# A change to a kernel

A Trainium2 kernel in raw Bass. Each change is traced through the code before it is run; then its result is given, and at the end why.

## The inputs

From the reference program:

~~~python
D_MODEL = 1024
BATCH = 1
SEQ = 512
DEPTH = 2
N_A_LAYERS = DEPTH // 2
N_B_LAYERS = DEPTH - N_A_LAYERS
M_EXPAND = 2
M_D_INNER = M_EXPAND * D_MODEL
M_HEADDIM = 64
M_HEADS = M_D_INNER // M_HEADDIM
M_GROUPS = 4
M_D_STATE = 128
M_D_CONV = 4
M_CHUNK = 128
M_CONV_DIM = M_D_INNER + 2 * M_GROUPS * M_D_STATE
M_IN_DIM = 2 * M_D_INNER + 2 * M_GROUPS * M_D_STATE + M_HEADS
SB_HEAD_DIM = 64
SB_HEADS = D_MODEL // SB_HEAD_DIM
SB_WIDTH = SB_HEADS * SB_HEAD_DIM
SB_BLOCK = 128
EPS = 1e-6
DEPTH_2 = 1
CHUNK = 64
PLE_DIM = 256
A_HEADS = 4
A_DK = 128
A_DV = 128
A_WIDTH = A_HEADS * A_DV
B_HEADS = 8
B_HD = 64
B_WIDTH = B_HEADS * B_HD
B_LEFT_CHUNKS = 8
B_BAND = (B_LEFT_CHUNKS + 1) * CHUNK
MAX_REL = 128
N_REL = 2 * MAX_REL + 1
D_FF = ((8 * D_MODEL // 3 + 255) // 256) * 256
IN_SIZES = (A_HEADS * A_DK, A_HEADS * A_DK, A_WIDTH, A_WIDTH,
            B_WIDTH, B_WIDTH, B_WIDTH,
            D_MODEL, D_MODEL)
D_IN = sum(IN_SIZES)
_drawn_inputs = setup_inputs
def setup_inputs(seed=0):
    out = dict(first_inputs(seed))
    for name, value in second_inputs(seed + 1).items():
        if name != "x":
            out[name + "_2"] = value
    return out
def setup_inputs(seed=0):
    import zlib
    import numpy as np
    out = dict(_drawn_inputs(seed))
    spreads = {}
    factors = {'ada_b': 4.221,
     'm_conv_b': 8.0,
     'm_d': 2.723,
     'm_norm_g': 3.727,
     'kv_ada_b': 8.0,
     'kv_norm_g': 7.299,
     'norm_mix_g_2': 7.525,
     'hgrn_onorm_g_2': 8.0,
     'attn_qnorm_g_2': 8.0,
     'attn_knorm_g_2': 8.0,
     'attn_rel_bias_2': 6.792,
     'norm_ffn_g_2': 7.11,
     'norm_ple_g_2': 64.0,
     'p_2': 3.873,
     'w_ple_gate_2': 5.779,
     'w_ple_proj_2': 3.864}
    for name, (base, spread) in spreads.items():
        noise = np.random.default_rng([zlib.crc32(name.encode()), seed]).standard_normal(out[name].shape)
        drawn = base * np.exp(spread * noise) if base else spread * noise
        out[name] = __import__('jax').numpy.asarray(drawn.astype(out[name].dtype))
    for name, factor in factors.items():
        out[name] = (out[name] * factor).astype(out[name].dtype)
    return out
~~~

## The kernel

This version passes the check below. Parts that the changes do not touch are left out, as marked.

~~~python
from contextlib import ExitStack
import numpy as np
import concourse.bass as bass
from concourse import mybir
F32 = mybir.dt.float32
F32R = mybir.dt.float32r
U8 = mybir.dt.uint8
ALU = mybir.AluOpType
ACT = mybir.ActivationFunctionType
AX = mybir.AxisListType.X
S = 512
D = 1024
EPS = 1e-6
DFF = 2816
NB = D // 128
# ... lines 16 to 58 left out
VEC = [("c", 8), ("ada_b", 48), ("norm_g", 16), ("conv_w", 96), ("conv_b", 24), ("m_d", 16),
# ... lines 60 to 68 left out
VOFF, VLEN = offsets(VEC)
COFF, CLEN = offsets(CON)
class Later(list):
    pass
class Queue:
    def __init__(self, name, sem):
        self.name, self.sem, self.n, self.items, self.seen = name, sem, 0, [], {}
        self.held = []
    def wait(self, *after):
        for t in after:
            if t is None:
                continue
            if isinstance(t, Later) and not t:
                self.holder.flush()
                assert t
            if isinstance(t, list):
                self.wait(*t)
                continue
            sem, value = t
            if self.seen.get(id(sem), 0) < value:
                self.seen[id(sem)] = value
                self.items.append((None, sem, value))
    def do(self, fn, *after):
        self.wait(*after)
        self.n += 1
        self.items.append((fn, self.sem, 1))
        return (self.sem, self.n)
    def many(self, fns, *after):
        self.wait(*after)
        for fn in fns[:-1]:
            self.items.append((fn, None, 0))
        self.n += 1
        self.items.append((fns[-1], self.sem, 1))
        return (self.sem, self.n)
    def quiet(self, fn, *after):
        self.wait(*after)
        self.items.append((fn, None, 0))
    def later(self, fn, *after):
        mark = Later()
        self.flush()
        self.held.append((mark, fn, after))
        return mark
    def flush(self):
        while self.held:
            mark, fn, after = self.held.pop(0)
            mark.append(self.do(fn, *after))
    def last(self):
        self.flush()
        return (self.sem, self.n) if self.n else None
    def dma(self, fn, sem, count, *after):
        self.wait(*after)
        self.items.append((fn, sem, 16))
        return (sem, 16 * count)
    def play(self, eng):
        for fn, sem, value in self.items:
            if fn is None:
                eng.wait_ge(sem, value)
            else:
                i = fn(eng)
                if sem is not None:
                    i.then_inc(sem, value)
class Slot:
    def __init__(self, ap):
        self.ap, self.rel = ap, []
    def take(self):
        r, self.rel = self.rel, []
        return r
class Ring:
    def __init__(self, slots):
        self.slots, self.i = slots, -1
    def next(self):
        self.i += 1
        return self.slots[self.i % len(self.slots)]
def program(nc, wstream, astream, vec, con, masks, xT, pT, rbx, out, scratch, pscr):
    ctx = ExitStack()
    with ctx:
        sbt = lambda n, shape, dt=F32, c=ctx: c.enter_context(nc.sbuf_tensor(n, shape, dt))
        sem = lambda n: ctx.enter_context(nc.semaphore(n))
        PE, V, A, G, SP = (Queue(n, sem("s_" + n)) for n in ("pe", "dve", "act", "pool", "sp"))
# ... lines 148 to 154 left out
        HH = sbt("HH", [128, NB, S], F32R)
        HL = sbt("HL", [128, NB, S], F32R)
        cv = sbt("cv", [128, VLEN])
        cc = sbt("cc", [128, CLEN])
        mk = sbt("mk", [128, 7, 128], U8)
        ada = sbt("ada", [128, 64])
        G1 = sbt("G1", [128, 32])
        cact = sbt("cact", [128, 8])
        SQ = sbt("SQ", [128, S])
        R = sbt("R", [128, S])
        tmpr = Ring([Slot(sbt(f"tmp{i}", [128, S])) for i in range(3)])
        banks = [ctx.enter_context(nc.psum_tensor(f"bank{i}", [128, S], F32)) for i in range(8)]
        dense = Ring([Slot(b) for b in banks[:3]])
        aux = [Slot(b) for b in banks[3:]]
        vcol = lambda name: cv[:, VOFF[name][0]:VOFF[name][0] + VOFF[name][1]]
        ccol = lambda name: cc[:, COFF[name][0]:COFF[name][0] + COFF[name][1]]
# ... lines 171 to 185 stand in the diff
            starts.append(at)
            at += 128 * chunk_words(spec)
        s_raw = [sem(f"s_raw{i}") for i in range(RAW)]
# ... lines 189 to 191 left out
        loaded, split = {}, {}
        def emit_dma(upto):
            while st["dma"] <= min(upto, len(plan) - 1):
# ... lines 195 to 197 left out
                src = wstream[starts[i]:starts[i] + 128 * n].rearrange("(p n) -> p n", p=128)
# ... lines 199 to 218 left out
        def use(kind):
            i = st["use"]
            assert plan[i][0] == kind, (plan[i], kind)
            st["use"] += 1
            emit_split(i)
# ... lines 224 to 243 stand in the diff
                o = VOFF["kv_ada_b"][0] + 2 * (i - 12)
            else:
                o = VOFF["ada_b"][0] + 24 + 2 * (i - 20)
            return 2 * i, cv[:, o:o + 2]
        ada_at = {"use": 0, "load": 0}
        ada_ready = {}
        def ada_load(slot, s, count, *after):
# ... lines 251 to 262 stand in the diff
            kb = plan[i][1][2]
            wh = whi[:, b, 0:kb * ncols].rearrange("p (k n) -> p k n", k=kb)
            wl = wlo[:, b, 0:kb * ncols].rearrange("p (k n) -> p k n", k=kb)
            fns = []
            for k in range(kb):
                for m, (w, x) in enumerate(((wh, hh), (wh, hl), (wl, hh))):
                    wa, xa = w[:, k, n0:n1], x[:, kb0 + k, t0:t1]
                    l, r = (xa, wa) if token_major else (wa, xa)
# ... lines 271 to 276 stand in the diff
                    next(gen)
            except StopIteration as stop:
                return stop.value
        def gblocks(i, js, ncols, h, ht, bks, first=True, last=True, kb0=0):
            PE.wait(split[i][1], split[i][2], *[b.take() for b in bks] if first else [])
            fns = [mm3(i, kb0, 128 * j, 128 * j + 128, ncols, h, b.ap[:, :], 0, S, first, last, False)
                   for j, b in zip(js, bks)]
            kb = plan[i][1][2]
            for k in range(kb):
                PE.wait(ht[kb0 + k])
                for n in range(len(js)):
                    for m in range(3):
                        if (k, n, m) == (kb - 1, len(js) - 1, 2):
                            t = PE.do(fns[n][3 * k + m])
                        else:
                            PE.quiet(fns[n][3 * k + m])
                if k < kb - 1:
                    yield
            w_rel[split[i][0]] = [t]
            return t
        def gblock(i, j, ncols, h, ht, bank, first=True, last=True, kb0=0):
            return (yield from gblocks(i, (j,), ncols, h, ht, (bank,), first, last, kb0))
        def blocks(*args, **more):
            return run(gblocks(*args, **more))
        def block(*args, **more):
            return run(gblock(*args, **more))
        def block_tok(i, tb, ncols, h, ht, bank, half, first):
            fns = mm3(i, 0, 0, ncols, ncols, h, bank.ap[:, 256 * half:256 * half + ncols],
                      128 * tb, 128 * tb + 128, True, True, True)
            t = PE.many(fns, split[i][1], split[i][2], ht, bank.take() if first else None)
            w_rel[split[i][0]] = [t]
            return t
        class SumSq:
            def __init__(self, n, acc=None, onesm=None):
                self.n, self.k, self.onesm = n, 0, ones if onesm is None else onesm
                self.acc, self.t, self.free = SQ if acc is None else acc, None, None
            def add(self, src, after, scale=None):
                k, self.k = self.k, self.k + 1
                sc = 1.0 if scale is None else scale
                if k == 0 and self.n > 1:
                    self.t = A.do(lambda e: e.activation(self.acc[:, :], src, ACT.Square, scale=sc), after, PE.last())
                    return
                q = tmpr.next()
                t = A.do(lambda e: e.activation(q.ap[:, :], src, ACT.Square, scale=sc), after, q.take())
                if k < self.n - 1:
                    self.t = G.do(lambda e: e.tensor_tensor(self.acc[:, :], self.acc[:, :], q.ap[:, :], ALU.add), t, self.t)
                    q.rel = [self.t]
                else:
                    self.q, self.tq = q, t
            def sum(self, bank):
                assert self.k == self.n
                free = bank.take()
                if self.n > 1:
                    PE.do(lambda e: e.matmul(bank.ap[:, :], self.onesm, self.acc[:, :], start=True, stop=False),
                          self.t, t_con, free)
                t = PE.do(lambda e: e.matmul(bank.ap[:, :], self.onesm, self.q.ap[:, :], start=(self.n == 1), stop=True),
                          self.tq, t_con, free)
                self.q.rel = [t]
                return t
        def rsqrt(bank, count, dst, after, free):
            t = A.do(lambda e: e.activation(dst, bank.ap[:, :], ACT.Ln, scale=1.0 / count, bias=eps_ap), after,
                     t_eps, free)
            bank.rel = [t]
# ... lines 340 to 348 stand in the diff
                if shift is None:
                    th = A.do(lambda e, q=q, k=k: e.activation(HH[:, k, :], q.ap[:, :], ACT.Copy), t, hfree)
                    tl = (G.do if k % 2 else V.later)(lambda e, q=q, k=k: e.tensor_tensor(
                        HL[:, k, :], q.ap[:, :], HH[:, k, :].bitcast(F32), ALU.subtract), t, th, hfree)
                else:
                    th = A.do(lambda e, q=q, k=k: e.activation(
                        HH[:, k, :], q.ap[:, :], ACT.Identity, bias=shift[:, k:k + 1]), t, hfree)
                    tl = V.later(lambda e, q=q, k=k: e.scalar_tensor_tensor(
                        HL[:, k, :], q.ap[:, :], shift[:, k:k + 1], HH[:, k, :].bitcast(F32),
                        ALU.add, ALU.subtract), t, th, hfree)
                q.rel = [th, tl]
                out_t.append([th, tl])
            return out_t
        def fence(*queues):
            marks = [q.last() for q in (PE, V, A, G)]
            for q in queues or (V, A, G):
                q.wait(*[m for m in marks if m])
            return marks
        def gain(dst, g, scale, t):
            return V.do(lambda e: e.scalar_tensor_tensor(dst, scale, 1.0, g, ALU.add, ALU.mult), t, t_vec)
# ... lines 369 to 373 left out
        t_c = V.do(lambda e: e.tensor_tensor(cact[:, :], sg[:, :], vcol("c"), ALU.mult), t, t_vec)
# ... lines 375 to 377 left out
        for n in range(8):
            ada_load(Slot(psb(f"A{n}", [128, 2048])[:, :]), sem(f"s_a{n}"), 1)
# ... lines 380 to 392 stand in the diff
        psb = lambda n, shape, dt=F32: sbt(n, shape, dt, ph)
        Y = psb("Y", [128, 16, S])
        XS = [psb(f"XS{i}", [128, 4, S]) for i in range(2)]
        BC = [psb(f"BC{i}", [128, 2, S]) for i in range(2)]
        AC = [psb(f"AC{i}", [128, 8, 128]) for i in range(2)]
        aslot = Slot(psb("aslot", [128, 2048])[:, :])
# ... lines 399 to 404 stand in the diff
        E = psb("E", [128, 8, 128])
        EA = psb("EA", [128, 4, 128])
# ... lines 407 to 412 left out
        U = [Slot(psb(f"U{i}", [128, S + 3])) for i in range(2)]
        cbh = psb("cbh", [128, 24])
        WE = psb("WE", [128, 4, 8])
# ... lines 416 to 421 stand in the diff
        xb, dd, ac = (YT[0:32, :, :].rearrange("p a b -> p (a b)"), EA[0:32, :, :].rearrange("p a b -> p (a b)"),
                      E[0:32, 0:4, :].rearrange("p a b -> p (a b)"))
        dtb, alog = cv[0:32, VOFF["dtb"][0]:VOFF["dtb"][0] + 1], cv[0:32, VOFF["alog"][0]:VOFF["alog"][0] + 1]
        tb_ = V.do(lambda e, bank=bank: e.tensor_scalar(xb, bank.ap[0:32, :], dtb, None, ALU.add), t)
        bank.rel = [tb_]
# ... lines 427 to 437 left out
        s_sc = sem("s_sc")
        t_sc = SP.dma(lambda e: e.dma_start(scratch, ac), s_sc, 1, t_ac)
        bank = dense.next()
        fns = []
        for n, src in ((0, dd), (1, ac)):
# ... lines 443 to 447 left out
        t1 = V.do(lambda e, b=bank: e.tensor_copy(dtk[:, :, :], b.ap[:, 0:128].rearrange("p (c h) -> p c h", c=4)), t)
        t_tk = V.do(lambda e, b=bank: e.tensor_copy(atk[:, :, :], b.ap[:, 128:256].rearrange("p (c h) -> p c h", c=4)), t)
        bank.rel = [t1, t_tk]
        for u in U:
            t_u = V.do(lambda e, u=u: e.memset(u.ap[:, 0:3], 0.0))
# ... lines 453 to 458 stand in the diff
            bank.rel = [tu]
            q = tmpr.next()
            w = lambda j: cv[:, VOFF["conv_w"][0] + 24 * j + blk:VOFF["conv_w"][0] + 24 * j + blk + 1]
# ... lines 462 to 468 left out
            ta = A.do(lambda e: e.activation(h.ap[:, :], q.ap[:, :], ACT.Tanh), t, h.take())
# ... lines 470 to 487 left out
        H = (HH, HL)
# ... lines 489 to 491 left out
        def in_proj(g):
# ... lines 493 to 511 left out
            for c in range(2):
                i = use("z")
                for j in range(2):
                    bank = dense.next()
# ... lines 516 to 524 stand in the diff
        prev = {}
        def ssd(g):
            p = g % 2
            xs, bc = XS[p], BC[p]
            def load(c):
                src = scratch[8 * g:8 * g + 8, 128 * c:128 * c + 128].partition_broadcast(128)
                b = c % 2
                t = SP.dma(lambda e: e.dma_start(AC[b][:, :, :], src), s_ac[b], 2 * g + c // 2 + 1, t_sc, ac_rel[b], t_ac)
                ac_rel[b] = []
                return t
            loads = {0: load(0), 1: load(1)}
            yield
            def prep(c):
# ... lines 538 to 575 left out
                    prev["xw"] = txw
                if c > 0:
# ... lines 578 to 591 stand in the diff
                cs = slice(128 * c, 128 * c + 128)
                bd, bo, bs = aux[2], aux[3], aux[4]
# ... lines 594 to 606 left out
                if c < 3:
# ... lines 608 to 610 left out
                    else:
# ... lines 612 to 614 left out
                        t = V.do(lambda e: e.tensor_tensor(ST[:, :, :], ST[:, :, :], bsv, ALU.add), t, ts)
                    bs.rel = [t]
                    prev["st"] = t
# ... lines 618 to 623 stand in the diff
                    fns.append(lambda e, h=h, q=q, o=o: e.matmul(
                        bd.ap[o:o + 64, 128 * q:128 * q + 128], xd[:, h, :], E[:, h, :], start=True, stop=True))
                td = PE.many(fns, r["m"], r["xd"], bd.take())
# ... lines 627 to 636 left out
                for q in range(4):
                    tt = V.do(lambda e, q=q, yv=yv: e.scalar_tensor_tensor(
                        xs[:, q, cs], xs[:, q, cs], cv[:, VOFF["m_d"][0] + 4 * g + q:VOFF["m_d"][0] + 4 * g + q + 1],
                        yv[:, q, :], ALU.mult, ALU.add), t)
                if c == 0:
# ... lines 642 to 650 stand in the diff
            done = []
# ... lines 652 to 654 left out
            xs_rel[p] = [done[-1]]
# ... lines 656 to 665 stand in the diff
                    Y[:, n, :], Y[:, n, :], cv[:, VOFF["m_norm_g"][0] + n:VOFF["m_norm_g"][0] + n + 1], R[:, :],
                    ALU.mult, ALU.mult), rt)
            ssd_done[g] = done
            yield
        def weave(*gens):
            live = [[g, n, 0] for g, n in gens]
            while live:
                g = min(live, key=lambda x: x[2] / x[1])
                g[2] += 1
                try:
# ... lines 676 to 685 stand in the diff
            return [th, tl]
        xt = [t_x] * NB
# ... lines 688 to 698 left out
        def out_proj(g):
            o = 4 * (g % 2)
            marks = [None] * 8
            for q in range(4):
                marks[o + q] = split_act(Y[:, 4 * g + q, :], HH[:, o + q, :], HL[:, o + q, :], ssd_done[g][q],
                                         h_rel[g % 2], G if q % 2 else V)
            yield
            for i2 in range(2):
                i = use("out")
                for j in range(4):
                    n = 4 * i2 + j
                    bank = dense.next()
                    t = yield from gblock(i, j, 512, H, marks, bank, kb0=o)
                    residual(bank, t, n, 16)
# ... lines 713 to 733 stand in the diff
        ph = ExitStack()
        KT = psb("KT", [128, NB, S])
        VT = psb("VT", [128, 4, D])
        QT = psb("QT", [128, NB, S])
        OZ = psb("OZ", [128, NB, S])
        W = psb("W", [128, 12, S])
        ATr = Ring([Slot(psb(f"AT{i}", [128, 4, 128])) for i in range(3)])
        wslots = [Slot(W[:, 4 * n:4 * n + 4, :].rearrange("p a b -> p (a b)")) for n in range(3)]
# ... lines 742 to 784 stand in the diff
        qt, zt = {}, {}
# ... lines 786 to 790 left out
        def sb_proj():
            for i4 in range(4):
                i = use("q")
                bks = [dense.next(), dense.next()]
# ... lines 795 to 823 left out
        def attend_unit(h, tb):
# ... lines 825 to 828 left out
            tz = PE.do(lambda e: e.matmul(z, QT[o:o + 64, n, 128 * tb:128 * tb + 128], KT[o:o + 64, n, 0:hi],
# ... lines 830 to 846 stand in the diff
            yield
            bt = tbanks.next()
            tt = PE.many([lambda e, s=s: e.transpose(bt.ap[:, 128 * s:128 * s + 128], av[:, 128 * s:128 * s + 128], ident)
# ... lines 850 to 867 left out
        def pipelined(units, depth):
            units = list(units)
            live = []
            k = 0
            while units or live:
                for g in list(live):
                    try:
                        next(g)
                    except StopIteration:
                        live.remove(g)
                if units and len(live) < depth:
                    g = units.pop(0)
# ... lines 880 to 893 stand in the diff
        for n in range(NB):
            marks.append(split_act(OZ[:, n, :], HH[:, n, :], HL[:, n, :], gated[n], hfree, G if n % 2 else V))
        s1, s2 = SumSq(NB), SumSq(NB, acc=R)
        gm = V.do(lambda e: e.tensor_tensor(G1[:, 24:32], vcol("final_g"), vcol("mix_g"), ALU.mult), t_vec)
        for i4 in range(4):
            i = use("so")
            bks = [dense.next(), dense.next()]
# ... lines 901 to 916 left out
        aux[1].rel = [t]
        t = A.do(lambda e: e.activation(r2.ap[:, :], r2.ap[:, :], ACT.Ln, scale=1.0 / D, bias=eps_ap), t)
        t = A.do(lambda e: e.activation(r2.ap[:, :], r2.ap[:, :], ACT.Exp, scale=-0.5), t)
        rt = V.do(lambda e: e.tensor_tensor(R[:, :], r1.ap[:, :], r2.ap[:, :], ALU.mult), t, t2)
        r2.rel = [rt]
        V.wait(gm)
        ht = modulated(G1[:, 24:32], None, PE.last(), xt, rt)
# ... lines 924 to 927 left out
        r1.rel = [xt[NB - 1]]
# ... lines 929 to 931 left out
        OA = psb("OA", [128, 2, 4, S], F32R)
        QB = psb("QB", [128, 4, S])
        KB = psb("KB", [128, 4, S])
# ... lines 935 to 937 left out
        HQ = psb2("HQ", [128, 4, S])
# ... lines 939 to 941 left out
        GG = psb2("GG", [128, 4, S])
# ... lines 943 to 951 left out
        hq, hk, hf, hg, hi_ = {}, {}, {}, {}, []
        for i2 in range(2):
# ... lines 954 to 964 left out
        for i2 in range(2):
# ... lines 966 to 1007 left out
        def grow(m, used, ready):
# ... lines 1009 to 1018 left out
            t1 = V.do(lambda e: e.tensor_tensor(
                q4[:, :, 1, :], q4[:, :, 1, :], tt[:, :, 0].unsqueeze(2).to_broadcast([128, nb, m]), ALU.mult),
                used, ready)
            t2 = V.do(lambda e: e.tensor_tensor(
                k4[:, :, 0, :], k4[:, :, 0, :], tt[:, :, 1].unsqueeze(2).to_broadcast([128, nb, m]), ALU.mult))
            if m == 128:
                return [t1, t2]
# ... lines 1026 to 1042 stand in the diff
                for pr in range(2):
                    bank = dense.next()
                    block_tok(i, 2 * pr, 256, H, ht[:], bank, 0, True)
# ... lines 1046 to 1062 left out
            for dst, marks, gname in ((QB, qbt, "qn"), (KB, kbt, "kn")):
                for i2 in range(2):
                    i = use("in2")
                    for j in range(2):
                        bank = dense.next()
                        t = yield from gblock(i, j, 256, H, ht, bank)
                        n = 2 * i2 + j
# ... lines 1070 to 1076 stand in the diff
                for pr in range(2):
                    bank = dense.next()
                    block_tok(i, 2 * pr, 256, H, ht[:], bank, 0, True)
# ... lines 1080 to 1087 left out
        def hgrn_rest():
# ... lines 1089 to 1091 left out
            for m, pairs in ((128, ((0, 1), (2, 3))), (256, ((0, 2), (1, 2), (0, 3), (1, 3)))):
# ... lines 1093 to 1096 left out
                for s, tb in pairs:
# ... lines 1098 to 1103 left out
                    ta = A.do(lambda e, bank=bank, o=o: e.activation(
# ... lines 1105 to 1108 left out
            for tb in range(4):
                bank = sb2.next()
                fns = []
# ... lines 1112 to 1117 left out
                t = PE.many(fns, V.last(), A.last(), hi_, bank.take())
                ta = A.do(lambda e, bank=bank, tb=tb: e.activation(
                    HQ[:, :, 128 * tb:128 * tb + 128], bank.ap[:, :].rearrange("p (h t) -> p h t", h=4), ACT.Copy), t)
# ... lines 1121 to 1145 stand in the diff
        BW = Ring([Slot(psb2(f"BW{i}", [128, S])) for i in range(2)])
        PS = Ring([Slot(psb2(f"PS{i}", [128, S])) for i in range(3)])
# ... lines 1148 to 1152 left out
        s_bw = [sem("s_bw0"), sem("s_bw1")]
# ... lines 1154 to 1237 left out
        weave((pipelined([band_unit(h, tb) for h in range(8) for tb in range(4)], 4), 36), (chain(gates_a(), branch_a()), 96))
        sgb_free = [None] * 4
        for i2 in range(2):
# ... lines 1241 to 1255 left out
        hfree = PE.last()
        marks = []
# ... lines 1258 to 1262 left out
        for i4 in range(4):
# ... lines 1264 to 1274 left out
        rt = rsqrt(aux[0], D, R[:, :], t, V.last())
        ht = modulated(vcol("ffn_g"), None, PE.last(), xt, rt)
# ... lines 1277 to 1309 left out
        hfree = PE.last()
        pq = [tmpr.next(), tmpr.next()]
        pm = {}
        for k in range(2):
            t = SP.dma(lambda e, k=k: e.dma_start(pq[k].ap[:, :], pT[:, k, :]), sem(f"s_p{k}"), 1, pq[k].take())
# ... lines 1315 to 1317 left out
        for i4 in range(4):
# ... lines 1319 to 1328 left out
        s_pw = [sem(f"s_pw{n}") for n in range(3)]
# ... lines 1330 to 1343 left out
        ht = modulated(vcol("ple_g"), None, PE.last(), xt, rt)
        marks = fence()
# ... lines 1346 to 1348 left out
        ppl = [SP.dma(lambda e, n=n: e.dma_start(PP[:, n, :], pscr[n]), sem(f"s_pl{n}"), 1, marks, ppt) for n in range(8)]
        s_out = sem("s_out")
        for i4 in range(4):
# ... lines 1352 to 1364 left out
        SP.wait((s_out, 128))
# ... lines 1366 to 1385 left out
def constants():
# ... lines 1387 to 1393 left out
    con = np.concatenate([ident, np.ones((128, 128), np.float32), bones, cmask, smask, amask], axis=1)
    masks = np.stack([((s // (2 * m)) == (t // (2 * m))) & ((s // m) % 2 == 0) & ((t // m) % 2 == 1)
                      for m in (1, 2, 4, 8, 16, 32, 64)], axis=1).astype(np.float32).reshape(128, 896)
    return np.ascontiguousarray(con), np.ascontiguousarray(masks)
def kernel(**inputs):
# ... lines 1399 to 1401 left out
    parts = []
    for _, (name, k0, kb, cols) in weight_plan():
# ... lines 1404 to 1407 left out
        w = np.concatenate([w[:, c:c + n] for c, n in cols], axis=1)
        parts.append(w.reshape(kb, 128, -1).transpose(1, 0, 2).reshape(-1))
# ... lines 1410 to 1415 stand in the diff
    first[1, 0:32] = a["m_a_log"][0]
    vec = np.concatenate([
# ... lines 1418 to 1423 left out
    con, masks = constants()
# ... lines 1425 to 1434 left out
    scratch = nc.dram_tensor("scratch", (32, 512), F32, kind="Internal").ap()
# ... lines 1436 to 1439 left out
~~~

## The check

Each version is built for the chip and then run in the instruction-level simulator with its race detector on. The run must end, and the outputs must be finite and agree with the reference within bounds. A version can fail by a data race, a semaphore race, a deadlock, NaN or inf, wrong values, a read of memory that it has not written, or a refusal by the build. The simulator fills memory that was never written with NaN and refuses most reads of bytes that still belong to an earlier tile. The race detector takes semaphore waits and drains, with what follows from them, as order. Queue order serves between TensorE's matmuls and transposes, except in the row-tile case below; on another engine it does not order a compute instruction's write after an earlier compute instruction's read, whatever the distance. It also counts as data races, when nothing orders them, two engines on one PSUM bank and 32-partition quadrant, reads included; two matmuls from different row tiles of one tiling mode into one bank and quadrant; and two Pool instructions in which different Q7 cores both read or both write the same 16 partitions, the cores being counted from each operand's start partition. A wait on an engine's compute instruction covers its earlier compute instructions. Most reads of SBUF or PSUM bytes last written under another tensor's name are refused, padding included.

## Change 1, to the kernel above

~~~diff
--- before.py
+++ after.py
@@ -171,15 +171,10 @@
         ident, ones, bones = ccol("ident"), ccol("ones"), ccol("bones")
         cmask, smask, amask = ccol("cmask"), ccol("smask"), ccol("amask")
         ld = []
-        m0, m1 = tmpr.slots[0], tmpr.slots[1]
-        for n, (dst, src) in enumerate(((cv[:, :], vec), (cc[:, :], con), (m0.ap[:, :], masks[:, 0:512]),
-                                        (m1.ap[:, 0:384], masks[:, 512:896]))):
+        for n, (dst, src) in enumerate(((cv[:, :], vec), (cc[:, :], con))):
             ld.append(A.dma(lambda e, d=dst, s=src: e.dma_start(d, s), sem(f"s_ld{n}"), 1))
         t_x = SP.dma(lambda e: e.dma_start(X[:, :, :], xT), sem("s_ldx"), 1)
         t_vec, t_con = ld[0:2]
-        m0.rel = [V.do(lambda e: e.tensor_copy(mk[:, 0:4, :], m0.ap[:, :].rearrange("p (a b) -> p a b", a=4)), ld[2])]
-        m1.rel = [V.do(lambda e: e.tensor_copy(mk[:, 4:7, :], m1.ap[:, 0:384].rearrange("p (a b) -> p a b", a=3)), ld[3])]
-        t_mk = m1.rel[0]
         plan = weight_plan()
         starts, at = [], 0
         for _, spec in plan:
@@ -224,20 +219,9 @@
             emit_split(i + 1)
             emit_dma(i + 1)
             return i
-        def ada_chunk(slot, loaded, col, bias, bank):
-            w = slot.ap
-            t = V.do(lambda e: e.tensor_scalar(w[:, 0:256], w[:, 0:256], cact[:, 0:1], None, ALU.mult), loaded, t_c)
-            for k in range(1, 8):
-                t = V.do(lambda e, k=k: e.scalar_tensor_tensor(
-                    w[:, 0:256], w[:, 256 * k:256 * k + 256], cact[:, k:k + 1], w[:, 0:256], ALU.mult, ALU.add), t)
-            tm = PE.many([lambda e, j=j: e.matmul(
-                bank.ap[:, j:j + 1], w[:, 128 * j:128 * j + 128], ones[:, 0:1], start=True, stop=True)
-                for j in range(2)], t, t_con, bank.take())
-            slot.rel = [tm]
-            t = V.later(lambda e: e.tensor_tensor(ada[:, col:col + 2], bank.ap[:, 0:2], bias, ALU.add), tm, t_vec)
-            bank.rel = [t]
-            return t
         def next_bias(i):
+            if i < 8:
+                i = i // 2 + (0 if i % 2 else 4)
             if i < 12:
                 o = VOFF["ada_b"][0] + 2 * i
             elif i < 20:
@@ -251,12 +235,29 @@
             i = ada_at["load"]
             ada_at["load"] += 1
             ada_ready[i] = (slot, SP.dma(lambda e: e.dma_start(slot.ap, astream[i]), s, count, slot.take(), *after))
-        def ada_step():
+        def ada_piece(then=None, bank=None):
             i = ada_at["use"]
             ada_at["use"] += 1
-            slot, t = ada_ready.pop(i)
+            slot, loaded = ada_ready.pop(i)
             col, bias = next_bias(i)
-            return ada_chunk(slot, t, col, bias, dense.next())
+            w = slot.ap
+            t = V.do(lambda e: e.tensor_scalar(w[:, 0:256], w[:, 0:256], cact[:, 0:1], None, ALU.mult), loaded, t_c)
+            for k in range(1, 8):
+                t = V.do(lambda e, k=k: e.scalar_tensor_tensor(
+                    w[:, 0:256], w[:, 256 * k:256 * k + 256], cact[:, k:k + 1], w[:, 0:256], ALU.mult, ALU.add), t)
+                if k % 2:
+                    yield
+            yield
+            bank = bank or dense.next()
+            tm = PE.many([lambda e, j=j, bank=bank: e.matmul(
+                bank.ap[:, j:j + 1], w[:, 128 * j:128 * j + 128], ones[:, 0:1], start=True, stop=True)
+                for j in range(2)], t, t_con, bank.take())
+            slot.rel = [tm]
+            yield
+            bank.rel = [V.do(lambda e, bank=bank: e.tensor_tensor(ada[:, col:col + 2], bank.ap[:, 0:2], bias, ALU.add), tm, t_vec)]
+            if then:
+                then()
+            yield
         def mm3(i, kb0, n0, n1, ncols, h, bank_ap, t0, t1, kfirst, klast, token_major):
             b = split[i][0]
             hh, hl = h
@@ -271,6 +272,22 @@
                     fns.append(lambda e, l=l, r=r, o=bank_ap, s=(kfirst and k == 0 and m == 0),
                                z=(klast and k == kb - 1 and m == 2): e.matmul(o, l, r, start=s, stop=z))
             return fns
+        def chain(*gens):
+            for g in gens:
+                yield from g
+        soon_list = []
+        def soon(steps, fn):
+            soon_list.append([steps, fn])
+        def ticking(gen):
+            for _ in gen:
+                for x in list(soon_list):
+                    x[0] -= 1
+                    if x[0] <= 0:
+                        soon_list.remove(x)
+                        x[1]()
+                yield
+            while soon_list:
+                soon_list.pop(0)[1]()
         def run(gen):
             try:
                 while True:
@@ -340,9 +357,9 @@
             return A.do(lambda e: e.activation(dst, dst, ACT.Exp, scale=-0.5), t)
         lnexp = lambda: A.items.append((lambda e: e.preload_act_table_set("natural_log_exp_and_others"), None, 0))
         exptanh = lambda: A.items.append((lambda e: e.preload_act_table_set("exp_and_others"), None, 0))
-        def modulated(gains, shift, hfree, xt, rt):
+        def modulated(gains, shift, hfree, xt, rt, ks=range(NB)):
             out_t = []
-            for k in range(NB):
+            for k in ks:
                 q = tmpr.next()
                 t = V.do(lambda e, q=q, k=k: e.scalar_tensor_tensor(
                     q.ap[:, :], X[:, k, :], gains[:, k:k + 1], R[:, :], ALU.mult, ALU.mult), xt, rt, q.take())
@@ -380,13 +397,42 @@
         ss = SumSq(NB)
         for k in range(NB):
             ss.add(X[:, k, :], t_x)
-        t = ss.sum(aux[0])
-        rt = rsqrt(aux[0], D, R[:, :], t, None)
-        for _ in range(8):
-            t_ada = ada_step()
-        tg = gain(G1[:, 0:8], cv[:, VOFF["norm_g"][0]:VOFF["norm_g"][0] + 8], ada[:, 8:16], t_ada)
-        V.wait(tg)
-        ht = modulated(G1[:, 0:8], ada[:, 0:8], None, t_x, rt)
+        def ada_first(i, bank):
+            slot, loaded = ada_ready.pop(i)
+            ada_at["use"] += 1
+            col, bias = next_bias(i)
+            w = slot.ap
+            fns = [lambda e, j=j, k=k: e.matmul(
+                bank.ap[:, j:j + 1], w[:, 256 * k + 128 * j:256 * k + 128 * j + 128], cact[:, k:k + 1],
+                start=(k == 6), stop=False) for j in range(2) for k in (6, 7)]
+            last = [lambda e, j=j: e.matmul(
+                bank.ap[:, j:j + 1], w[:, 128 * j:128 * j + 128], ones[:, 0:1], start=False, stop=True) for j in range(2)]
+            t = V.do(lambda e: e.tensor_scalar(w[:, 0:256], w[:, 0:256], cact[:, 0:1], None, ALU.mult), loaded, t_c)
+            for k in range(1, 6):
+                t = V.do(lambda e, k=k: e.scalar_tensor_tensor(
+                    w[:, 0:256], w[:, 256 * k:256 * k + 256], cact[:, k:k + 1], w[:, 0:256], ALU.mult, ALU.add), t)
+            PE.wait(loaded, t_c, t_con, bank.take())
+            for j in range(2):
+                PE.quiet(fns[2 * j])
+                PE.quiet(fns[2 * j + 1])
+                tm = PE.do(last[j], t)
+            return bank, tm, col, bias
+        def finish_first(i, parts):
+            for bank, tm, col, bias in parts:
+                t = V.do(lambda e, bias=bias, bank=bank, col=col: e.tensor_tensor(ada[:, col:col + 2], bank.ap[:, 0:2], bias, ALU.add), tm, t_vec)
+                bank.rel = [t]
+            o = VOFF["norm_g"][0] + 2 * i
+            V.wait(gain(G1[:, 2 * i:2 * i + 2], cv[:, o:o + 2], ada[:, 8 + 2 * i:10 + 2 * i], t))
+            return modulated(G1[:, 0:8], ada[:, 0:8], None, t_x, rt, range(2 * i, 2 * i + 2))
+        ht, parts = [], []
+        for i in range(4):
+            parts.append([ada_first(2 * i + n, aux[1 + (2 * i + n) % 4]) for n in range(2)])
+            if i == 0:
+                t = ss.sum(aux[0])
+                rt = rsqrt(aux[0], D, R[:, :], t, None)
+            if i > 0:
+                ht += finish_first(i - 1, parts[i - 1])
+        ht += finish_first(3, parts[3])
         t_fence = fence()
         ph.close()
         ph = ExitStack()
@@ -399,6 +445,8 @@
         s_as = sem("s_as")
         as_n = [0]
         def ada_next(*after):
+            if ada_at["load"] == 20:
+                return
             as_n[0] += 1
             ada_load(aslot, s_as, as_n[0], *after)
         ada_next(t_fence)
@@ -416,6 +464,9 @@
         EL = psb("EL", [128, 4, 8])
         dtk = psb("dtk", [128, 4, 32])
         atk = psb("atk", [128, 4, 32])
+        m0, m1 = tmpr.next(), tmpr.next()
+        t0 = SP.dma(lambda e: e.dma_start(m0.ap[:, :], masks[:, 0:512]), sem("s_m0"), 1, m0.take())
+        t1 = SP.dma(lambda e: e.dma_start(m1.ap[:, 0:384], masks[:, 512:896]), sem("s_m1"), 1, m1.take())
         i = use("dt")
         bank = dense.next()
         t = block(i, 0, 128, (HH, HL), ht, bank)
@@ -453,6 +504,9 @@
             u.rel = [t_u]
         t_cbh = V.do(lambda e: e.tensor_scalar(cbh[:, :], vcol("conv_b"), 0.5, None, ALU.mult), t_vec)
         exptanh()
+        m0.rel = [V.do(lambda e: e.tensor_copy(mk[:, 0:4, :], m0.ap[:, :].rearrange("p (a b) -> p a b", a=4)), t0)]
+        m1.rel = [V.do(lambda e: e.tensor_copy(mk[:, 4:7, :], m1.ap[:, 0:384].rearrange("p (a b) -> p a b", a=3)), t1)]
+        t_mk = m1.rel[0]
         def conv_silu(bank, t, blk, dst, free):
             u = next_u()
             tu = A.do(lambda e: e.activation(u.ap[:, 3:S + 3], bank.ap[:, :], ACT.Copy, scale=0.5), t, u.take())
@@ -516,9 +570,6 @@
                     t = yield from gblock(i, j, 256, H, ht, bank)
                     y_t[g].append(twice_silu(bank, t, Y[:, 4 * g + 2 * c + j, :], None))
                     yield
-            ada_step()
-            ada_next()
-            yield
         s_ac = [sem("s_ac0"), sem("s_ac1")]
         ac_rel = [[], []]
         e_rel = [None]
@@ -578,14 +629,13 @@
                     tea = A.do(lambda e: e.activation(EA[0:64, :, :], AC_[0:64, 0::2, :], ACT.Exp), t_bc, prev.get("ea"))
                     tea = A.do(lambda e: e.activation(EA[64:128, :, :], AC_[64:128, 1::2, :], ACT.Exp), tea)
                     r["ea"] = tea
+                yield
                 tm = V.do(lambda e: e.tensor_tensor(
                     E[:, :, :], E[:, :, :], CB[:, :].unsqueeze(1).to_broadcast([128, 8, 128]), ALU.mult), te, tcb)
                 prev["cb"] = tm
                 r["m"] = tm
                 r["el"] = tel
                 ac_rel[c % 2] = [td, te, tm, tel, tw] + ([tea] if c > 0 else [])
-                if c < 2:
-                    loads[c + 2] = load(c + 2)
                 return r
             def finish(c, r):
                 xd = XD[c % 2]
@@ -618,6 +668,7 @@
                 else:
                     prev["sto"] = to
                 yield
+                yield
                 fns = []
                 for h in range(8):
                     q, o = h // 2, 64 * (h % 2)
@@ -642,9 +693,10 @@
                     bd.rel = [tt]
                 return tt
             for c in range(4):
-                r = prep(c)
+                r = yield from prep(c)
                 yield
-                yield
+                if c in (1, 2):
+                    loads[c + 1] = load(c + 1)
                 tt = yield from finish(c, r)
                 yield
             bc_rel[p] = [PE.last()]
@@ -656,10 +708,17 @@
             ss = SumSq(4)
             for q in range(4):
                 ss.add(Y[:, 4 * g + q, :], done[q])
+                yield
+            yield
+            yield
+            yield
             t = ss.sum(aux[2])
+            yield
+            yield
             lnexp()
             rt = rsqrt(aux[2], 512, R[:, :], t, V.last())
             exptanh()
+            yield
             for q in range(4):
                 n = 4 * g + q
                 done[q] = V.do(lambda e, n=n: e.scalar_tensor_tensor(
@@ -676,10 +735,9 @@
                     next(g[0])
                 except StopIteration:
                     live.remove(g)
-        for _ in in_proj(0):
-            pass
+        weave((in_proj(0), 80), (chain(*[ada_piece(ada_next) for _ in range(2)]), 16))
         for g in range(1, 4):
-            weave((in_proj(g), 81), (ssd(g - 1), 23))
+            weave((in_proj(g), 80), (ssd(g - 1), 38), (chain(*[ada_piece(ada_next) for _ in range(2)]), 16))
         def split_act(src, hi, lo, t, free, eng=None):
             th = A.do(lambda e: e.activation(hi, src, ACT.Copy), t, free)
             tl = (G.do if eng is G else V.later)(lambda e: e.tensor_tensor(lo, src, hi.bitcast(F32), ALU.subtract), t, th, free)
@@ -713,21 +771,9 @@
                     if g == 3:
                         sx.add(X[:, n, :], xt[n])
                     yield
-                if g < 3:
-                    ada_step()
-                    if ada_at["load"] < 20:
-                        ada_next()
-                    if i2 == 1 and g < 2:
-                        ada_step()
-                        ada_next()
-                    yield
             h_rel[g % 2] = PE.last()
-        def chain(*gens):
-            for g in gens:
-                yield from g
-        weave((chain(out_proj(0), out_proj(1)), 70), (ssd(3), 20))
-        for _ in chain(out_proj(2), out_proj(3)):
-            pass
+        weave((chain(out_proj(0), out_proj(1)), 66), (ssd(3), 38), (chain(*[ada_piece(ada_next) for _ in range(2)]), 16))
+        weave((chain(out_proj(2), out_proj(3)), 66), (chain(*[ada_piece(ada_next) for _ in range(2)]), 30))
         lnexp()
         t_fence = fence()
         ph.close()
@@ -742,43 +788,45 @@
         s_w = [sem(f"s_w{n}") for n in range(3)]
         for n in range(3):
             ada_load(wslots[n], s_w[n], 1, t_fence)
-        def ada_more():
-            i = ada_at["use"]
-            ada_step()
-            n = (i - 20) % 3
-            if ada_at["load"] < 32:
-                ada_load(wslots[n], s_w[n], (i - 20) // 3 + 2)
+        def ada_more(count):
+            for _ in range(count):
+                i = ada_at["use"]
+                n = (i - 20) % 3
+                yield from ada_piece(lambda: ada_at["load"] < 32 and ada_load(wslots[n], s_w[n], (i - 20) // 3 + 2), aux[4])
         t = sx.sum(aux[0])
         rt = rsqrt(aux[0], D, R[:, :], t, V.last())
         tg = gain(G1[:, 8:16], vcol("kv_norm_g"), ada[:, 32:40], V.last())
         V.wait(tg)
         ht = modulated(G1[:, 8:16], ada[:, 24:32], PE.last(), xt, rt)
         kt, vt = {}, []
-        for i4 in range(4):
-            i = use("kv")
-            bks = [dense.next(), dense.next()]
-            if i4 == 0:
-                t = blocks(i, (0, 1), 256, H, ht, bks)
-            for j in range(2):
-                bank = bks[j]
-                if i4:
-                    t = block(i, j, 256, H, ht, bank)
-                n = 2 * i4 + j
-                kt[n] = A.do(lambda e, n=n, bank=bank: e.activation(KT[:, n, :], bank.ap[:, :], ACT.Copy), t)
-                bank.rel = [kt[n]]
-            ada_more()
-        for i4 in range(4):
-            i = use("kv")
-            for pr in range(2):
-                bank = dense.next()
-                block_tok(i, 2 * pr, 256, H, ht[:], bank, 0, True)
-                t = block_tok(i, 2 * pr + 1, 256, H, ht[:], bank, 1, False)
-                t = A.do(lambda e, pr=pr, i4=i4, bank=bank: e.activation(
-                    VT[:, 2 * pr:2 * pr + 2, 256 * i4:256 * i4 + 256],
-                    bank.ap[:, :].rearrange("p (a n) -> p a n", a=2), ACT.Copy), t)
-                bank.rel = [t]
-                vt.append(t)
-                ada_more()
+        def kv_proj():
+            for i4 in range(4):
+                i = use("kv")
+                bks = [dense.next(), dense.next()]
+                if i4 == 0:
+                    t = yield from gblocks(i, (0, 1), 256, H, ht, bks)
+                for j in range(2):
+                    bank = bks[j]
+                    if i4:
+                        t = yield from gblock(i, j, 256, H, ht, bank)
+                    n = 2 * i4 + j
+                    kt[n] = A.do(lambda e, n=n, bank=bank: e.activation(KT[:, n, :], bank.ap[:, :], ACT.Copy), t)
+                    bank.rel = [kt[n]]
+                    yield
+            for i4 in range(4):
+                i = use("kv")
+                for pr in range(2):
+                    bank = dense.next()
+                    block_tok(i, 2 * pr, 256, H, ht[:], bank, 0, True)
+                    yield
+                    t = block_tok(i, 2 * pr + 1, 256, H, ht[:], bank, 1, False)
+                    t = A.do(lambda e, pr=pr, i4=i4, bank=bank: e.activation(
+                        VT[:, 2 * pr:2 * pr + 2, 256 * i4:256 * i4 + 256],
+                        bank.ap[:, :].rearrange("p (a n) -> p a n", a=2), ACT.Copy), t)
+                    bank.rel = [t]
+                    vt.append(t)
+                    yield
+        weave((kv_proj(), 76), (ada_more(12), 92))
         tg = gain(G1[:, 16:24], cv[:, VOFF["norm_g"][0] + 8:VOFF["norm_g"][0] + 16], ada[:, 48:56], V.last())
         V.wait(tg)
         ht = modulated(G1[:, 16:24], ada[:, 40:48], PE.last(), xt, rt)
@@ -830,17 +878,21 @@
                                           start=True, stop=True), qt[n], kt[n], bz.take())
             a, zc = aring.next(), zring.next()
             av, zv = a.ap[:, 0:hi], zc.ap[:, 0:hi]
-            tz = A.do(lambda e: e.activation(zv, z, ACT.Copy), tz, zc.take())
+            yield
+            tz = V.do(lambda e: e.tensor_copy(zv, z), tz, zc.take())
             bz.rel = [tz]
             t = V.do(lambda e: e.tensor_scalar(av, zv, 30.0, None, ALU.min), tz, a.take())
+            yield
             t = A.do(lambda e: e.activation(av, av, ACT.Exp), t)
             t = A.do(lambda e: e.activation(av, av, ACT.Ln, bias=1.0), t)
             yield
             t = V.do(lambda e: e.tensor_tensor(av, zv, av, ALU.max), t)
             t = V.do(lambda e: e.tensor_tensor_scan(av[:, ::-1], smask[:, S - hi:S][:, ::-1], av[:, ::-1], 0.0,
                                                     ALU.mult, ALU.add), t)
-            t = V.do(lambda e: e.tensor_tensor(av, zv, av, ALU.subtract), t)
+            yield
+            t = G.do(lambda e: e.tensor_tensor(av, zv, av, ALU.subtract), t)
             zc.rel = [t]
+            yield
             ta = A.do(lambda e: e.activation(av, av, ACT.Exp), t)
             t = G.do(lambda e: e.tensor_tensor(av[:, hi - 128:hi], av[:, hi - 128:hi], amask, ALU.mult), ta)
             yield
@@ -880,14 +932,14 @@
                     live.append(g)
                     next(g)
                 yield
-        aring = Ring([Slot(W[:, n, :]) for n in range(6)])
-        zring = Ring([Slot(W[:, 6 + n, :]) for n in range(6)])
+        aring = Ring([Slot(W[:, n, :]) for n in range(7)])
+        zring = Ring([Slot(W[:, 7 + n, :]) for n in range(5)])
         for q in aring.slots + zring.slots:
             q.rel = [PE.last(), V.last()]
         proj = sb_proj()
         for _ in range(2):
             next(proj)
-        weave((pipelined([attend_unit(h, tb) for h in range(16) for tb in range(4)], 6), 69), (proj, 112))
+        weave((pipelined([attend_unit(h, tb) for h in range(16) for tb in range(4)], 9), 73), (proj, 112))
         exptanh()
         marks = []
         hfree = PE.last()
@@ -1026,17 +1078,20 @@
             t3 = V.do(lambda e: e.tensor_tensor(nxt, tt[:, :, 0], tt[:, :, 1], ALU.mult))
             return [t1, t2, t3]
         qbt, kbt, vbt = {}, {}, []
-        def head_norm(src, n, mark, gname):
+        def head_norm(src, n, marks, gname):
             ss = SumSq(1, onesm=bones)
-            ss.add(src[:, n, :], mark)
+            ss.add(src[:, n, :], marks[n])
             b = aux[2 + n % 2]
-            t = ss.sum(b)
-            r = tmpr.next()
-            rt = rsqrt(b, 64, r.ap[:, :], t, r.take())
-            t = V.do(lambda e: e.scalar_tensor_tensor(src[:, n, :], src[:, n, :], vcol(gname), r.ap[:, :],
-                                                      ALU.mult, ALU.mult), rt, t)
-            r.rel = [t]
-            return t
+            def sums():
+                t = ss.sum(b)
+                def norm():
+                    r = tmpr.next()
+                    rt = rsqrt(b, 64, r.ap[:, :], t, r.take())
+                    marks[n] = V.do(lambda e: e.scalar_tensor_tensor(src[:, n, :], src[:, n, :], vcol(gname), r.ap[:, :],
+                                                                     ALU.mult, ALU.mult), rt, t)
+                    r.rel = [marks[n]]
+                soon(3, norm)
+            soon(4, sums)
         def in2_rest():
             for i2 in range(2):
                 i = use("in2")
@@ -1070,7 +1125,7 @@
                         marks[n] = A.do(lambda e, bank=bank, n=n, dst=dst: e.activation(
                             dst[:, n, :], bank.ap[:, :], ACT.Copy), t)
                         bank.rel = [marks[n]]
-                        marks[n] = head_norm(dst, n, marks[n], gname)
+                        head_norm(dst, n, marks, gname)
                         yield
             for i2 in range(2):
                 i = use("in2")
@@ -1121,25 +1176,32 @@
                 bank.rel = [ta]
                 yield
             lnexp()
-            for h in range(4):
-                b = aux[h % 2]
-                ss = SumSq(1)
-                ss.add(HQ[:, h, :], ta)
-                t = ss.sum(b)
-                r = tmpr.next()
-                rt = rsqrt(b, 128, r.ap[:, :], t, r.take())
-                t = V.do(lambda e, h=h, r=r: e.scalar_tensor_tensor(HQ[:, h, :], HQ[:, h, :], vcol("onorm"), r.ap[:, :],
-                                                                    ALU.mult, ALU.mult), rt)
-                r.rel = [t]
-                t = V.do(lambda e, h=h: e.scalar_tensor_tensor(GG[:, h, :], HQ[:, h, :], 0.5, GG[:, h, :],
-                                                               ALU.mult, ALU.mult), t, hg[h])
-                oat.append(split_act(GG[:, h, :], OA[:, 0, h, :], OA[:, 1, h, :], t, None))
+            sums = []
+            for h in range(6):
+                if h < 4:
+                    ss = SumSq(1)
+                    ss.add(HQ[:, h, :], ta)
+                    sums.append(ss)
+                if 0 < h < 5:
+                    sums[h - 1] = sums[h - 1].sum(aux[(h - 1) % 2])
+                if h > 1:
+                    norm_out(h - 2, sums[h - 2])
                 yield
+                yield
+        def norm_out(h, t):
+            r = tmpr.next()
+            rt = rsqrt(aux[h % 2], 128, r.ap[:, :], t, r.take())
+            t = V.do(lambda e: e.scalar_tensor_tensor(HQ[:, h, :], HQ[:, h, :], vcol("onorm"), r.ap[:, :],
+                                                      ALU.mult, ALU.mult), rt)
+            r.rel = [t]
+            t = V.do(lambda e: e.scalar_tensor_tensor(GG[:, h, :], HQ[:, h, :], 0.5, GG[:, h, :],
+                                                      ALU.mult, ALU.mult), t, hg[h])
+            oat.append(split_act(GG[:, h, :], OA[:, 0, h, :], OA[:, 1, h, :], t, None))
         oat = []
         OFF = [psb2("OFF", [128, 4, 128])] + [
             b[:, 512 * k:512 * k + 512].rearrange("p (h t) -> p h t", h=4)
             for b, k in ((HT[0], 0), (HT[0], 1), (HT[0], 2), (HT[0], 3), (HT[1], 1))]
-        weave((chain(hgrn(), hgrn_rest()), 60), (in2_rest(), 115))
+        weave((chain(hgrn(), hgrn_rest()), 72), (ticking(in2_rest()), 115))
         fence()
         ph2.close()
         ph2 = ExitStack()
@@ -1410,6 +1472,7 @@
     wstream = np.concatenate(parts)
     mod = [a["ada_w"][0], a["kv_ada_w"], a["ada_w"][1]]
     parts = [w.reshape(8, 128, -1, 256).transpose(2, 1, 0, 3).reshape(-1, 128, 2048) for w in mod]
+    parts[0][0:8] = parts[0][[4, 0, 5, 1, 6, 2, 7, 3]]
     astream = np.concatenate(parts)
     first = np.zeros((2, 128), np.float32)
     first[0, 0:32] = a["m_dt_bias"][0]
~~~

### Trace

1. Hunks in order.
   - Load head: mask DMAs on A and the two mk copies are removed; `t_mk` goes with them.
   - `ada_chunk`/`ada_step` become the generator `ada_piece`; `next_bias` permutes chunks 0..7.
   - `chain` is moved up; `soon`/`ticking` are added.
   - `modulated` gains `ks`.
   - `ada_first`/`finish_first` use aux[1..4], slots A0..A7, ada, G1.
   - `ada_next` stops at load 20.
   - Mask DMAs go to SP, into two tmpr slots, with semaphores s_m0 and s_m1, tokens `t0`, `t1`.
   - The mk copies sit after `exptanh()`.
   - ssd: extra yields, `prep` a generator, AC loads moved.
   - Weave weights change; `ada_more` and `kv_proj` are woven, with aux[4].
   - `attend_unit`: z copy moved to V, a subtract moved to G, rings 7 and 5, depth 9.
   - `head_norm` is deferred; `norm_out` is staggered.
   - Host: `parts[0][0:8]` is permuted.

2. Permutation. For i=0 `next_bias` gives 4, so column 8; i=1 gives 0, column 0; i=2 gives 5, column 10; i=7 gives 3, column 6. The host order `[4, 0, 5, 1, 6, 2, 7, 3]` places the same chunks. ada_w[0] has 3072 columns, so 12 chunks, and the fancy index copies before assignment. The two sides agree.

3. `ada_first` accumulation. For j=0 the matmuls are k=6 with start, k=7, then `last[0]`; only then does j=1 start. Does the start for j=1 clear bits for column 0? By the Trainium skill's PSUM page `first_mm` clears bits, not data, over the bank; column 0's group is already complete, so its data stays. V accumulates chunks 0..5 in place in columns 0:256, while PE reads 1536:2048 directly; `last[j]` waits on `t` from V. Loaded data and `cact` are covered by `PE.wait(loaded, t_c, t_con, bank.take())`.

4. aux banks there. i=0 uses aux 1,2; i=1 uses 3,4; i=2 uses 1,2 again, and `finish_first(0, ...)` ran at the end of trip 1 and set `bank.rel = [t]`. i=3 takes 3,4 after `finish_first(1)`. ss.sum uses aux[0] alone. The takes carry the needed waits.

5. `finish_first`: can A read a shift column before it is written? `modulated` has A wait on a V multiply which comes after `V.wait(gain(...))`, and the gain waits on the second ada add. V's progress covers the earlier add, so columns 2i, 2i+1 and 8+2i, 9+2i are ordered. For i=3 the gains are G1[:,6:8], the last pair.

6. Removed block. The copies used to wait on `ld[2]` and `ld[3]`, the tokens of the two mask DMAs. Which tokens do the new copies wait on? The new DMA lines are:
   `t0 = SP.dma(lambda e: e.dma_start(m0.ap[:, :], masks[:, 0:512]), sem("s_m0"), 1, m0.take())`
   `t1 = SP.dma(lambda e: e.dma_start(m1.ap[:, 0:384], masks[:, 512:896]), sem("s_m1"), 1, m1.take())`
   So t0 = (s_m0, 16) and t1 = (s_m1, 16) at this point. The writes wait for previous users through `take()`.

7. Between there and the copies, the unchanged code runs in the same function scope, after the `use("dt")` block:
   `t1 = V.do(lambda e, b=bank: e.tensor_copy(dtk[:, :, :], ...), t)`, followed by `t_tk` and `bank.rel = [t1, t_tk]`.
   This rebinds `t1` to (s_dve, n). The memsets of U and `t_cbh` follow, then `exptanh()`, then
   `m1.rel = [V.do(lambda e: e.tensor_copy(mk[:, 4:7, :], m1.ap[:, 0:384]...), t1)]`.
   The wait evaluated here is s_dve >= n, an earlier Vector instruction, not s_m1 >= 16.

8. Could another wait cover the DMA? s_m1 is created inline by `sem("s_m1")` and its only holder was `t1`; after the rebinding no printed line can name it. The DMA `t_sc` is on SP too, with its own semaphore s_sc, and the Trainium skill's DMA page says DMAs through the same engine or queue are not ordered and only the completion semaphore at its full count shows the data landed. The dt block waits on weights and `ht`, and `t` comes from PE. The left-out lines in between cannot hold this token in `t1` past the rebinding, unless an unseen alias exists, and the printed code makes none.

   So V reads m1's 128 x 384 fp32 bytes with no direct wait on the SP write's own semaphore. A later tmpr user of m1 waits only for the copy. `t0`: no printed line rebinds it, so the m0 copy waits s_m0 >= 16.

9. Is it instead a read of unwritten memory? tmpr slots were used by `modulated` before, under the same tensor name, so the bytes hold old finite data. A late DMA would give wrong masks in mk[:, 4:7], but the unordered pair itself is flagged first.

10. `ada_piece` banks. `dense.next()` is taken, PE writes, one yield, then `rel` is set. gblock advances the 3-slot dense ring about once per eight yields in `in_proj` and once per four in `out_proj`, so three advances do not fit into that gap in the printed weaves.

11. ssd. With c=1, `load(2)` is queued after prep(1), taking `ac_rel[0]` set by prep(0); c=2 queues `load(3)` with `ac_rel[1]` set by prep(1). prep(2) uses `loads[2]`, already present. The rest of `finish` is partly left out.

12. `attend_unit`. Unit k takes its slots in its second step and frees zc in its fifth, at pipeline trip k+4; unit k+5 takes that zc at trip k+6. The a slot is presumably freed at the transposes in step 8, trip k+7, though that line is left out; unit k+7 takes it at trip k+8. The ring sizes total 7 + 5 = 12, equal to W's 12 rows. The G subtract has SBUF operands only; V reads z from PSUM, which is legal. PSUM rings here are left out.

13. `head_norm`, `norm_out`, `ticking`: remaining deferred work is drained at the end of `ticking`. For `norm_out`, h runs 0..3 with sums from aux[h % 2]; sum h+1 uses the other bank, and sum h+2 comes one trip after `norm_out(h)` has set `bank.rel` through rsqrt. Nothing fails in these.

14. Weighing. The build shows no illegal operand, and SP, V and PE have no wait cycle in the printed lines. The one fault is the lost wait: `t1` is rebound before the mk[:, 4:7] copy, so the Vector read has no direct wait on the mask DMA into m1. The forecast is a data race reported on that temporary.

Verdict before the run: it fails with a data race (chance of passing: 4 in 100).

### Result

The version failed with a data race.

~~~text
RaceCondition: Single-core race (core 0)
WRITE(tmp2) without proper synchronization with prior op READ(tmp2) which is PE instruction #4127, but this WRITE is only synchronized with PE instructions through #4126.
Prior Instruction I-5322 :  PE Matmult wait:S[s_act]>=669 out=[dt.float32@bank4_set:[[512, 128], [1, 512]]] in=[dt.float32@tmp2_set:[[512, 128], [1, 512]], dt.float32@cc_set+128:[[1152, 128], [1, 128]]] start_tensor_calc=True stop_tensor_calc=True tile_size=(128, 128) tile_position=(0, 0)  update:S[s_pe]++1
Current Instruction I-13170 : ACT Activation out=[dt.float32@tmp2_set:[[512, 128], [1, 512]]] in=[dt.float32@HQ_set+1024:[[2048, 128], [1, 512]], 0, 1, 0] func=ActivationFunctionType.Square  update:S[s_act]++1
~~~

## Trying a fix

PE #4127 reads `tmp2` with `ones` into bank4, which is `aux[1]`: the deferred sum of head 1 in `hgrn_rest`. The Activation, Square of `HQ+1024` (head 2), writes `tmp2` and is ordered only through PE #4126. `SumSq.add` takes a slot, but for the last square, here the only one, `rel` is set only in `sum()`. The change defers that. After `add(1)`, a `norm` and an `add` of `head_norm` can advance the three-slot `tmpr`; `add(2)`, issued before `sum(1)`, is then the third advance and finds `rel` empty. A repair must reserve the slot until its sum; `Ring.next` and `SumSq` do so for `head_norm` and `ssd` too. Summing before adding leaves at most two reserved. The rebound `t1` of step 7, another lost wait on a `tmpr` slot, is mended too.

~~~diff
--- before.py
+++ after.py
@@ -130,5 +130,5 @@
 class Slot:
     def __init__(self, ap):
-        self.ap, self.rel = ap, []
+        self.ap, self.rel, self.held = ap, [], False
     def take(self):
         r, self.rel = self.rel, []
@@ -138,6 +138,10 @@
         self.slots, self.i = slots, -1
     def next(self):
-        self.i += 1
-        return self.slots[self.i % len(self.slots)]
+        for _ in self.slots:
+            self.i += 1
+            slot = self.slots[self.i % len(self.slots)]
+            if not getattr(slot, "held", False):
+                return slot
+        raise AssertionError("all slots are held")
 def program(nc, wstream, astream, vec, con, masks, xT, pT, rbx, out, scratch, pscr):
     ctx = ExitStack()
@@ -341,4 +345,5 @@
                 else:
                     self.q, self.tq = q, t
+                    q.held = True
             def sum(self, bank):
                 assert self.k == self.n
@@ -350,4 +355,5 @@
                           self.tq, t_con, free)
                 self.q.rel = [t]
+                self.q.held = False
                 return t
         def rsqrt(bank, count, dst, after, free):
@@ -466,6 +472,6 @@
         atk = psb("atk", [128, 4, 32])
         m0, m1 = tmpr.next(), tmpr.next()
-        t0 = SP.dma(lambda e: e.dma_start(m0.ap[:, :], masks[:, 0:512]), sem("s_m0"), 1, m0.take())
-        t1 = SP.dma(lambda e: e.dma_start(m1.ap[:, 0:384], masks[:, 512:896]), sem("s_m1"), 1, m1.take())
+        t_m0 = SP.dma(lambda e: e.dma_start(m0.ap[:, :], masks[:, 0:512]), sem("s_m0"), 1, m0.take())
+        t_m1 = SP.dma(lambda e: e.dma_start(m1.ap[:, 0:384], masks[:, 512:896]), sem("s_m1"), 1, m1.take())
         i = use("dt")
         bank = dense.next()
@@ -505,6 +511,6 @@
         t_cbh = V.do(lambda e: e.tensor_scalar(cbh[:, :], vcol("conv_b"), 0.5, None, ALU.mult), t_vec)
         exptanh()
-        m0.rel = [V.do(lambda e: e.tensor_copy(mk[:, 0:4, :], m0.ap[:, :].rearrange("p (a b) -> p a b", a=4)), t0)]
-        m1.rel = [V.do(lambda e: e.tensor_copy(mk[:, 4:7, :], m1.ap[:, 0:384].rearrange("p (a b) -> p a b", a=3)), t1)]
+        m0.rel = [V.do(lambda e: e.tensor_copy(mk[:, 0:4, :], m0.ap[:, :].rearrange("p (a b) -> p a b", a=4)), t_m0)]
+        m1.rel = [V.do(lambda e: e.tensor_copy(mk[:, 4:7, :], m1.ap[:, 0:384].rearrange("p (a b) -> p a b", a=3)), t_m1)]
         t_mk = m1.rel[0]
         def conv_silu(bank, t, blk, dst, free):
@@ -1179,10 +1185,10 @@
             sums = []
             for h in range(6):
+                if 0 < h < 5:
+                    sums[h - 1] = sums[h - 1].sum(aux[(h - 1) % 2])
                 if h < 4:
                     ss = SumSq(1)
                     ss.add(HQ[:, h, :], ta)
                     sums.append(ss)
-                if 0 < h < 5:
-                    sums[h - 1] = sums[h - 1].sum(aux[(h - 1) % 2])
                 if h > 1:
                     norm_out(h - 2, sums[h - 2])
~~~

The slot of a last square now cannot be handed out before its sum has set `rel`. In the last weave `hgrn_rest` and `head_norm` each reserve one, so one of three stays free for `norm` and `norm_out`, which set `rel` at once. Elsewhere the skip acts only where an unsummed slot would have been reused. Risks: left-out code that holds a slot across yields, a bank shared with a deferred sum, or a later fault that the early stop hid. Passing is more likely than not. Chance of passing: 77 in 100.

The patched version passed the check.

The run confirms that no reported race, wrong value or failed slot search remains. The hold cures the fault: a reserved slot is passed over until `sum` records its reader. It keeps the staggering and the deferred norms. A reservation is not the only repair, as the try's "must" says: a buffer of its own for each deferred square would also keep it apart from the other draws. The try's "last weave" is the one of `hgrn_rest` with `in2_rest`; the kernel has a later one, of the `band_unit` generators. The hold, the reordering and the renamed mask tokens passed together, so none is proven alone, and the patched version was not run on a chip.

## Why change 1 failed

The rule comes from the code: a slot's next writer waits for its earlier users through what `rel` holds; past that, only some other wait can happen to order it. Before the change `add` and `sum` ran back to back in `head_norm` and in the loop of `hgrn_rest`, so `rel` was filled before the next draw.

A chip could be harmed too: the Trainium skill's architecture page says that engines synchronize only through semaphores, so the squares of head 2 may replace those of head 1 before PE reads them.

The trace in hindsight. The outcome was reached by a wrong cause: steps 7 to 9 and 14 blame the m1 copy, while the run stopped at the staggered norm of `hgrn_rest`.

Step 13, "Nothing fails in these", is false: it checked `aux` banks, but not `tmpr` slots between `add` and `sum`. Step 9, "the unordered pair itself is flagged first", is false: another pair was reported. Step 14, "The one fault is the lost wait", is false too.

The rebinding of `t1` is real, and the patched version mends it. Yet the failing run had already passed the m1 copy, which the later fences put before `hgrn_rest`, and it reported no race there. Why is not shown: left-out lines or the checker's coverage may account for it. No run tested that mend alone. Steps 8, 11 and 12 rested partly on left-out lines.

To carry over. When a change splits a take from the step that records the slot's last reader, count every draw from the same ring in between, by the same generator or another, against the ring's size. Check buffer slots as well as PSUM banks.
